# Hybrid block: differential attention, gated retention and an MLP

A Trainium2 kernel in raw Bass, and a series of changes to it. Each change is traced through the code, then its result is given.

The kernel runs differential attention over eight heads, gated retention over four, their merge, and an MLP in eight blocks. Most matrix products are built from rounded high parts and their remainders: Pool splits weight tiles from the two-slot `raw` ring, while ScalarE and VectorE split activations. PE fills projection banks, transpose banks and score banks in PSUM; ScalarE rounds, exponentiates and sums squares, and VectorE computes remainders, row maxima and norms. Results of the two branches go through DRAM scratch and return for the merge. Named semaphores with cumulative counts order all of this, and a `Tally` per engine and name supplies the value for most waits of PE, ScalarE and VectorE, with a per-trip term inside loops.

## The inputs

The reference program's inputs, by name, type and shape:

~~~text
x: float32 [1, 1024, 1024]
meta_tokens: float32 [16, 1024]
norm_mix_g: float32 [1, 1024]
w_in: float32 [1, 1024, 11264]
da_lambda_q1: float32 [1, 64]
da_lambda_k1: float32 [1, 64]
da_lambda_q2: float32 [1, 64]
da_lambda_k2: float32 [1, 64]
da_head_g: float32 [1, 128]
w_proj_da: float32 [1, 1024, 1024]
w_proj_ret: float32 [1, 2048, 1024]
w_out: float32 [1, 1024, 1024]
norm_mlp_g: float32 [1, 1024]
w_up: float32 [1, 1024, 4096]
w_down: float32 [1, 4096, 1024]
final_norm_g: float32 [1024]
~~~

## The kernel

This version passes the check below. Parts that the changes do not touch are left out, as marked.

~~~python
import math
from contextlib import ExitStack, contextmanager
import numpy as np
import concourse.bass as bass
from concourse import mybir
F32 = mybir.dt.float32
F32R = mybir.dt.float32r
I32 = mybir.dt.int32
ALU = mybir.AluOpType
ACT = mybir.ActivationFunctionType
AX_X = mybir.AxisListType.X
P = 128
D = 1024
KT = D // P
META = 16
SEQ = 1024
L = META + SEQ
TT = SEQ // P
PAD = P - META
LP = PAD + L
BANK = 512
HALF = SEQ // 2
EPS = 1e-6
MAP_ORIGIN = 16512
MAP_SIZE = 53000
DA_HEADS = 8
DH = 64
LAM_INIT = 0.8 - 0.6 * math.exp(-0.3 * 0)
DA_SCALE = DH ** -0.5
RET_HEADS = 4
RDK = D // RET_HEADS
RDV = 2 * D // RET_HEADS
DKT = RDK // P
DVT = RDV // P
FF = 4 * D
FF_BLOCK = 4
N_BLOCKS = FF // P // FF_BLOCK
KV_PARTS = [(0, META + 3 * P), (META + 3 * P, META + 6 * P), (META + 6 * P, L)]
KV_TILES = [(0, 4), (4, 7), (7, 9)]
Q_PARTS = [(META, META + HALF), (META + HALF, L)]
T_DA = 3 * DA_HEADS
T_RET = 12 * RET_HEADS
T_RPROJ = 4 * RET_HEADS
T_RING = T_DA + T_RET + T_RPROJ + KT + 2 * KT + KT
T_ALL = T_RING + N_BLOCKS * 2 * FF_BLOCK
class Tally:
    def __init__(self):
        self.n, self.turn, self.per = 0, None, 0
    def next(self, k=1):
        self.n += k
        return self.value()
    def value(self, back=0):
        v = self.n - back
        assert v > 0
        return v if self.turn is None else self.turn * self.per + v
    def value16(self):
        v = 16 * self.n
        assert v > 0
        return v if self.turn is None else self.turn * (16 * self.per) + v
class Tallies:
    def __init__(self):
        self.of = {}
    def __getitem__(self, name):
        return self.of.setdefault(name, Tally())
# ... lines 65 to 83 left out
CONST_IN = 16 * 5
DA_TURN = {
# ... lines 86 to 89 left out
}
RET_TURN = {
    "w_split": 12, "w_used": 12, "proj_full": 30, "proj_hi": 10, "proj_free0": 15, "proj_free1": 15,
    "tr_full": 20, "tr_hi": 12, "tr_free0": 10, "tr_free1": 10, "sk_full": 9, "k_hi": 8,
    "k_ready": 8, "st_full": 8, "st_free": 8, "s_hi": 8, "s_ready": 8, "p_mul": 8, "p_hi": 8,
    "p_ready": 8, "o_full": 8, "o_sq": 8, "o_free": 8, "g_sig": 8, "ry_out0": 4, "ry_out1": 4,
    "g_out0": 4, "g_out1": 4, "dve": 96, "dec": 1,
}
MLP_TURN = {
    "w_split": 8, "w_used": 8, "proj_full": 24, "proj_free0": 12, "proj_free1": 12,
    "f_sq": 8, "f_hi": 8, "f_lo": 8,
}
SIGNALS = {
    "const_in": "a constant is in", "x_a": "meta tokens or a tile of the first four is in",
    "x_b": "a tile of the last four is in", "raw_in0": "a weight tile is in", "raw_in1": "",
    "y_out0": "attention output is stored", "y_out1": "", "ry_out0": "retention output is stored",
    "ry_out1": "", "g_out0": "retention gate is stored", "g_out1": "",
    "y_in0": "a branch's tile (or its gate) is back", "y_in1": "", "h_in": "tokens are in h2",
    "fin_in": "the final gain is in", "out0": "a result tile is stored", "out1": "",
    "w_hi": "Pool rounded a weight tile", "w_split": "Pool split a weight tile",
    "w_used": "PE is done with a weight tile",
    "proj_full": "PE filled a projection bank", "proj_hi": "ScalarE rounded a projection bank",
    "proj_free0": "a projection bank has been read", "proj_free1": "",
    "tr_full": "PE filled a transpose bank", "tr_hi": "ScalarE rounded a transpose bank",
    "tr_free0": "a transpose bank has been read", "tr_free1": "",
    "pads": "VectorE cleared zero columns", "lam": "lambda's exponents are there",
    "lam_e": "and their exponentials", "diag": "diag(1 / rms) of a group of token tiles is there",
    "act": "ScalarE wrote a sum of squares", "dve": "VectorE wrote what it reads next",
    "sc_full": "PE filled a bank of scores", "sc_free": "VectorE read a bank of scores",
    "nb": "minus the rows' maxima are there", "expd": "exponentials and their sum are there",
    "a_ready": "the two maps are combined", "pv_full": "PE summed the values",
    "pv_low": "ScalarE read the low half of that sum", "pv_free": "VectorE read the high half",
    "y_ready": "four query tiles are normalised",
    "dec": "this head's decay is in `dec`", "sk_full": "PE wrote scores and keys by token",
    "k_hi": "ScalarE rounded the decayed keys", "k_ready": "their rest is there too",
    "st_full": "PE wrote a chunk's k^T v", "st_free": "VectorE added it to the state",
    "s_hi": "ScalarE rounded the state", "s_ready": "its rest is there too",
    "p_mul": "VectorE decayed the scores", "p_hi": "ScalarE rounded them",
    "p_ready": "their rest is there too", "o_full": "PE wrote a chunk's output",
    "o_sq": "ScalarE summed its squares", "o_free": "VectorE normalised it",
    "g_sig": "the gate's sigmoid is there",
    "y_mul": "a retention tile is gated", "y_hi": "ScalarE rounded a branch's tile",
    "y_split": "its rest is there too", "gated": "VectorE gated or added half a tile of `acc`",
    "mrg_hi": "ScalarE rounded a quarter of `acc`", "mrg_lo": "its rest is there too",
    "f_sq": "VectorE squared the hidden features", "f_hi": "ScalarE rounded them",
    "f_lo": "their rest is there too", "fin": "a result tile is normalised",
}
def key_pieces(i):
    n = META + P * (i + 1)
    return [(k, min(k + BANK, n)) for k in range(0, n, BANK)]
def block_groups(i):
    return [(k, min(k + 4, i + 2)) for k in range(0, i + 2, 4)]
def build(nc, t):
    ctx = ExitStack()
    with ctx:
        ctx.enter_context(nc.sbuf_tensor("map", [P, MAP_SIZE], F32))
        def at(name, offset, shape, dtype=F32):
            size = int(np.prod(shape))
            assert offset + size <= MAP_SIZE, (name, offset + size)
            return nc.alloc_sbuf_tensor_at(name, [P, *shape], dtype, offset=MAP_ORIGIN + 4 * offset)
        class Area:
            def __init__(self, start):
                self.at = start
            def take(self, name, shape, dtype=F32):
                here = self.at
                self.at += (int(np.prod(shape)) + 7) // 8 * 8
                return at(name, here, shape, dtype)
        keep = Area(0)
        ident = keep.take("ident", [P])
        ident_r = keep.take("ident_r", [P], F32R)
        vecs = keep.take("vecs", [2 * KT + 1])
        lamv = keep.take("lamv", [4, DH])
# ... lines 162 to 194 left out
        k_hi = a.take("k_hi", [2, L], F32R)
        k_lo = a.take("k_lo", [2, L], F32R)
        v_da = a.take("v_da", [2, 9, 2, P], F32R)
        at_hi = a.take("at_hi", [9, P], F32R)
        at_lo = a.take("at_lo", [9, P], F32R)
        z = a.take("z", [2, 2, LP])
        bias = a.take("bias", [L])
        vt = a.take("vt", [LP])
        y_low = a.take("y_low", [2, P])
        y_q = a.take("y_q", [4, P])
        y_st = a.take("y_st", [2, BANK])
        junk1 = a.take("junk1", [P])
        a = Area(work)
        rq_hi = a.take("rq_hi", [DKT, SEQ], F32R)
        rq_lo = a.take("rq_lo", [DKT, SEQ], F32R)
        rk_hi = a.take("rk_hi", [DKT, LP], F32R)
        rk_lo = a.take("rk_lo", [DKT, LP], F32R)
        rv_hi = a.take("rv_hi", [9, RDV], F32R)
        rv_lo = a.take("rv_lo", [9, RDV], F32R)
        kt_hi = a.take("kt_hi", [RDK], F32R)
        kt_lo = a.take("kt_lo", [RDK], F32R)
        s_hi = a.take("s_hi", [DKT, RDV], F32R)
        s_lo = a.take("s_lo", [DKT, RDV], F32R)
        p_hi = a.take("p_hi", [P], F32R)
        p_lo = a.take("p_lo", [P], F32R)
        state = a.take("state", [DKT, RDV])
        p_f = a.take("p_f", [P])
        o_n = a.take("o_n", [2, RDV])
        junk3 = a.take("junk3", [RDV])
        rvt = a.take("rvt", [LP])
        ry_st = a.take("ry_st", [2, DVT, P])
        sg = a.take("sg", [BANK])
        g_st = a.take("g_st", [2, BANK])
        a = Area(work)
        y_hi = a.take("y_hi", [KT, SEQ], F32R)
        y_lo = a.take("y_lo", [KT, SEQ], F32R)
        acc = a.take("acc", [KT, SEQ])
        y_in = a.take("y_in", [2, SEQ])
        g_in = a.take("g_in", [2, SEQ])
        gate = at("gate", a.at - 2 * SEQ, [2, BANK])
        h2 = at("h2", u_at, [TT, D])
        wd_hi = at("wd_hi", u_at + 8192, [FF_BLOCK, D], F32R)
        wd_lo = at("wd_lo", u_at + 8192 + 4096, [FF_BLOCK, D], F32R)
        f_at = work + 2 * KT * SEQ
        f_hi = at("f_hi", f_at, [FF_BLOCK, SEQ], F32R)
        f_lo = at("f_lo", f_at + 4096, [FF_BLOCK, SEQ], F32R)
        a = Area(f_at + 8192)
        o_st = a.take("o_st", [2, BANK])
        diag2 = a.take("diag2", [TT, P])
        f_r = a.take("f_r", [2, BANK])
        f_s = a.take("f_s", [2, BANK])
        g_fin = at("g_fin", work, [D])
        out_st = at("out_st", work + D, [2, D])
        psum = ctx.enter_context(nc.psum_tensor("psum", [P, 8, BANK], F32))
        PROJ, TR, SC, PV = 0, 2, 4, 6
        SK, ST, OUT = 4, 5, 7
        S = {name: ctx.enter_context(nc.semaphore(name)) for name in SIGNALS}
        block = ctx.enter_context(nc.Block())
        @block.sync
        def _(sp):
            for i in range(2):
                sp.dma_start(raw[:, i, :], t["w"][i]).then_inc(S[f"raw_in{i}"], 16)
            with sp.Fori(1, T_ALL // 2) as pair:
                for i in range(2):
                    sp.wait_ge(S["w_split"], pair * 2 + i - 1)
                    sp.dma_start(raw[:, i, :], t["w"][pair * 2 + i]).then_inc(S[f"raw_in{i}"], 16)
        @block.gpsimd
        def _(pool):
            def split(slot, landed, n, hi, lo, apart=True):
                pool.wait_ge(S[f"raw_in{slot}"], landed)
                if apart:
                    pool.nop(nofuse=True)
                nc.gpsimd.tensor_copy(hi, raw[:, slot, :]).then_inc(S["w_hi"], 1)
                pool.wait_ge(S["w_hi"], n)
                nc.gpsimd.tensor_tensor(lo, raw[:, slot, :], hi.bitcast(F32), ALU.subtract)\
                    .then_inc(S["w_split"], 1)
            for i in range(2):
                split(i, 16, i + 1, w_hi[:, i, :], w_lo[:, i, :], apart=False)
            with pool.Fori(1, T_RING // 2) as pair:
                for i in range(2):
                    pool.wait_ge(S["w_used"], pair * 2 + i - 1)
                    split(i, pair * 16 + 16, pair * 2 + i + 1, w_hi[:, i, :], w_lo[:, i, :])
            def mlp_block(b, first):
                n0 = T_RING + (0 if first else 8 * b)
                for j in range(8):
                    if j < 4:
                        back = 2 if (first or j >= 2) else 6
                        hi, lo = w_hi[:, j % 2, :], w_lo[:, j % 2, :]
                    else:
                        back = 8
                        hi, lo = wd_hi[:, j - 4, :], wd_lo[:, j - 4, :]
                    if first:
                        pool.wait_ge(S["w_used"], T_RING + j + 1 - back)
                        split(j % 2, 16 * ((T_RING + j) // 2 + 1), T_RING + j + 1, hi, lo,
                              apart=False)
                    else:
                        pool.wait_ge(S["w_used"], b * 8 + (T_RING + j + 1 - back))
                        split(j % 2, b * 64 + 16 * ((T_RING + j) // 2 + 1),
                              b * 8 + (T_RING + j + 1), hi, lo)
            mlp_block(0, True)
            with pool.Fori(1, N_BLOCKS) as b:
                mlp_block(b, False)
        @block.tensor
        def _(pe):
            seen = Tallies()
            turn = [0, 0, 0]
            def product(out, st_hi, st_lo, mv_hi, mv_lo, first, last):
                nc.tensor.matmul(out, st_hi, mv_hi, start=first, stop=False)
                nc.tensor.matmul(out, st_hi, mv_lo, start=False, stop=False)
                return nc.tensor.matmul(out, st_lo, mv_hi, start=False, stop=last)
            def next_weights():
                pe.wait_ge(S["w_split"], seen["w_split"].next())
            def take_proj():
                b = turn[0] % 2
                turn[0] += 1
                free = seen[f"proj_free{b}"]
                if free.n:
                    pe.wait_ge(S[f"proj_free{b}"], free.value())
                free.next()
                return PROJ + b
# ... lines 315 to 322 left out
            def project(slot, mv_h, mv_l, part, first_use, between=None):
                c0, c1 = part
                b = take_proj()
                for k in range(KT):
# ... lines 327 to 331 left out
                    if first_use and k == 0:
                        mm.then_inc(S["w_used"], first_use)
                    nc.tensor.matmul(psum[:, b, 0:c1 - c0], w_hi[:, slot, cols], mv_l[:, k, c0:c1],
                                     start=False, stop=False)
# ... lines 336 to 338 left out
            def all_free(name):
                for b in range(2):
                    pe.wait_ge(S[f"{name}{b}"], seen[f"{name}{b}"].value())
# ... lines 342 to 361 left out
            def da_group(g):
                if g in (0, 3, 6):
                    next_weights()
                    tile[0] += 1
                first = 1 if g in (0, 3, 6) and tile[0] > 1 else 0
                part = KV_PARTS[g % 3] if g < 6 else Q_PARTS[g - 6]
                project((tile[0] - 1) % 2, u_hi, u_lo, part, first)
# ... lines 369 to 401 left out
            def da_turn_y():
                pe.wait_ge(S["y_ready"], seen["y_ready"].next())
                b = take_tr()
                for j in range(4):
                    mm = nc.tensor.transpose(psum[:, b, j * P:(j + 1) * P], y_q[:, j, :], ident[:, :])
                mm.then_inc(S["tr_full"], 1)
# ... lines 408 to 456 left out
            def ret_turn_y(c):
                pe.wait_ge(S["o_free"], seen["o_free"].value())
                b = take_tr()
                for j in range(DVT):
                    mm = nc.tensor.transpose(psum[:, b, j * P:(j + 1) * P],
                                             o_n[:, c % 2, j * P:(j + 1) * P], ident[:, :])
                mm.then_inc(S["tr_full"], 1)
# ... lines 464 to 478 left out
            def ret_state(c):
                pe.wait_ge(S["k_ready"], seen["k_ready"].next())
                if seen["st_free"].n:
                    pe.wait_ge(S["st_free"], seen["st_free"].value())
                seen["st_free"].next()
                for d in range(DKT):
                    cols = slice(d * P, (d + 1) * P)
                    mm = product(psum[:, ST + d, :], kt_hi[:, cols], kt_lo[:, cols],
                                 rv_hi[:, c + 1, :], rv_lo[:, c + 1, :], True, True)
                mm.then_inc(S["st_full"], 1)
# ... lines 489 to 529 left out
                    def middle(c=c):
                        ret_out(c)
                        if c < TT - 1:
                            ret_state(c)
# ... lines 534 to 537 left out
            def operand_ready(n):
                pe.wait_ge(S["y_split"], seen["y_split"].next(n))
# ... lines 540 to 561 left out
            HALVES = [(0, HALF), (HALF, SEQ)]
# ... lines 563 to 575 left out
            def turn_o(g):
                last = (turn[0] - 1 - g) % 2
                b = take_tr()
                for j in range(4):
                    mm = nc.tensor.transpose(psum[:, b, j * P:(j + 1) * P],
                                             o_st[:, last, j * P:(j + 1) * P], ident[:, :])
                mm.then_inc(S["tr_full"], 1)
            def out_group(m, half, late=True):
                project(m % 2, y_hi, y_lo, HALVES[half], 1 - half)
                if late:
                    b = turn[0] % 2
                    pe.wait_ge(S[f"proj_free{b}"], seen[f"proj_free{b}"].value())
                    turn_o(1)
# ... lines 589 to 599 left out
            all_free("tr_free")
            pe.wait_ge(S["diag"], 3)
            for half in range(2):
                for m in range(KT):
                    b = take_tr()
                    for j in range(4):
                        mm = nc.tensor.matmul(psum[:, b, j * P:(j + 1) * P],
                                              h2[:, 4 * half + j, m * P:(m + 1) * P],
                                              diag2[:, 4 * half + j, :], start=True, stop=True)
                    mm.then_inc(S["tr_full"], 1)
            all_free("tr_free")
            def mlp(first):
                for j in range(FF_BLOCK):
                    next_weights()
                    for half in range(2):
                        n = (1 if first or j else 4) if half == 0 else 0
                        project(j % 2, y_hi, y_lo, HALVES[half], n)
                pe.wait_ge(S["f_lo"], seen["f_lo"].next(2 * FF_BLOCK))
                pe.wait_ge(S["w_split"], seen["w_split"].next(FF_BLOCK))
                for tok in range(TT):
                    for half in range(2):
                        b = take_proj()
                        out = slice(half * BANK, (half + 1) * BANK)
                        for k in range(FF_BLOCK):
# ... lines 624 to 626 left out
                            if (tok, half, k) == (0, 0, 0):
                                mm.then_inc(S["w_used"], 1)
                            nc.tensor.matmul(psum[:, b, :], f_hi[:, k, st], wd_lo[:, k, out],
                                             start=False, stop=False)
                            mm = nc.tensor.matmul(psum[:, b, :], f_lo[:, k, st], wd_hi[:, k, out],
                                                  start=False, stop=k == FF_BLOCK - 1)
                        mm.then_inc(S["proj_full"], 1)
            mlp(True)
            with seen.loop(pe, N_BLOCKS - 1, MLP_TURN):
                mlp(False)
        @block.scalar
        def _(act):
            seen = Tallies()
            turn = [0, 0]
            def wait(name, k=1):
                act.wait_ge(S[name], seen[name].next(k))
            def bank_proj():
                b = turn[0] % 2
                turn[0] += 1
                seen["proj_full"].next()
                seen[f"proj_free{b}"].next()
                return PROJ + b
            def bank_tr():
                b = turn[1] % 2
                turn[1] += 1
                seen["tr_full"].next()
                seen[f"tr_free{b}"].next()
                return TR + b
            def filled(name):
                act.wait_ge(S[name], seen[name].value())
            def free(b):
                return S[f"proj_free{b}" if b < TR else f"tr_free{b - TR}"]
            def step(ins):
                ins.then_inc(S["act"], 1)
                seen["act"].next()
            def settle():
                act.wait_ge(S["act"], seen["act"].value())
# ... lines 664 to 666 left out
            for dst, src in ((ident[:, :], t["ident"]), (bias[:, :], t["dist"]), (vecs[:, :], t["vecs"]),
                             (lamv[:, :, :], t["lamv"]), (decay[:, :, :], t["decay"])):
                act.dma_start(dst, src).then_inc(S["const_in"], 16)
            act.dma_start(x_meta[0:META, :], t["meta"]).then_inc(S["x_a"], 16)
            for j in range(TT):
                act.dma_start(x_in[:, j, :], t["x"][j * P:(j + 1) * P, :])\
                    .then_inc(S["x_a" if j < 4 else "x_b"], 16)
            act.wait_ge(S["pads"], 1)
            act.wait_ge(S["const_in"], CONST_IN)
            act.wait_ge(S["x_a"], 5 * 16)
            step(nc.scalar.activation(junk0[0:META, :], x_meta[0:META, :], ACT.Square,
                                      accum_out=ss[0:META, 0:1]))
            for part in range(2):
                if part:
                    act.wait_ge(S["x_b"], 4 * 16)
                for j in range(4 * part, 4 * part + 4):
                    settle()
                    step(nc.scalar.activation(junk0[:, :], x_in[:, j, :], ACT.Square,
                                              accum_out=ss[:, j + 1:j + 2]))
            act.wait_ge(S["lam"], 1)
            nc.scalar.activation(lam[:, 2:4], lam[:, 0:2], ACT.Exp).then_inc(S["lam_e"], 1)
            def norm_turned(g0, dst, c0, groups):
                for m in groups:
                    b = bank_tr()
                    filled("tr_full")
                    nc.scalar.activation(dst[:, m, c0:c0 + BANK], psum[:, b, :], ACT.Copy,
                                         scale=vecs[:, g0 + m:g0 + m + 1]).then_inc(S["tr_hi"], 1)
            norm_turned(0, u_hi, META, range(KT))
            b = bank_tr()
# ... lines 696 to 713 left out
            def da_values(part, p):
                b = bank_tr()
                filled("tr_full")
                t0, t1 = KV_TILES[part]
                nc.scalar.activation(v_da[:, p, t0:t1, 0, :],
                                     psum[:, b, 0:(t1 - t0) * P].rearrange("p (t n) -> p t n", n=P),
                                     ACT.Copy).then_inc(S["tr_hi"], 1)
            def da_turned(s):
                for g0, g1 in block_groups(s % TT):
                    b = bank_tr()
                    filled("tr_full")
                    nc.scalar.activation(at_hi[:, g0:g1, :],
                                         psum[:, b, 0:(g1 - g0) * P].rearrange("p (t n) -> p t n", n=P),
                                         ACT.Copy).then_inc(S["tr_hi"], 1)
# ... lines 728 to 742 left out
            def da_exp(s):
                wait("nb")
                nk = META + P * (s % TT + 1)
                for c in range(2):
                    zc = z[:, s % 2, c, PAD:PAD + nk]
                    nc.scalar.activation(zc, zc, ACT.Exp, bias=nb[:, c:c + 1], scale=DA_SCALE,
                                         accum_out=sums[:, s % 2, c:c + 1]).then_inc(S["expd"], 1)
            def da_low(s):
                wait("pv_full")
                nc.scalar.activation(y_low[:, s % 2, :], psum[:, PV + s % 2, P:2 * P], ACT.Copy,
                                     scale=rec[:, s % 2, 0:1]).then_inc(S["pv_low"], 1)
# ... lines 754 to 782 left out
            def ret_values(m, part):
                b = bank_tr()
                filled("tr_full")
                t0, t1 = KV_TILES[part]
                nc.scalar.activation(rv_hi[:, t0:t1, m * P:(m + 1) * P],
                                     psum[:, b, 0:(t1 - t0) * P].rearrange("p (t n) -> p t n", n=P),
                                     ACT.Copy).then_inc(S["tr_hi"], 1)
            def ret_hi(dst):
                b = bank_proj()
                filled("proj_full")
                nc.scalar.activation(dst, psum[:, b, 0:dst.shape[-1]], ACT.Copy)\
                    .then_inc(S["proj_hi"], 1)
            def ret_keys(head):
                nc.scalar.activation(kt_hi[:, :], psum[:, SK, P:P + RDK], ACT.Copy,
                                     scale=dec[:, P + 1:P + 2]).then_inc(S["k_hi"], 1)
            def ret_state():
                wait("st_free")
                nc.scalar.activation(s_hi[:, :, :], state[:, :, :], ACT.Copy).then_inc(S["s_hi"], 1)
            def ret_y(head, c):
                b = bank_tr()
                filled("tr_full")
# ... lines 804 to 814 left out
            with seen.loop(act, RET_HEADS, RET_TURN) as head:
# ... lines 816 to 833 left out
                for d in range(DKT):
                    for part in range(2):
                        ret_hi(rq_hi[:, d, part * HALF:(part + 1) * HALF])
                wait("dec")
                wait("sk_full")
                ret_keys(head)
                ret_state()
                for c in range(TT):
                    wait("p_mul")
                    seen["sk_full"].next()
                    nc.scalar.activation(p_hi[:, :], p_f[:, :], ACT.Copy).then_inc(S["p_hi"], 1)
                    if c < TT - 1:
                        ret_keys(head)
                    wait("o_full")
                    nc.scalar.activation(junk3[:, :], psum[:, OUT, :], ACT.Square,
                                         scale=dec[:, P:P + 1],
                                         accum_out=ss[:, c % 2:c % 2 + 1]).then_inc(S["o_sq"], 1)
                    if c < TT - 1:
                        ret_state()
                    b = bank_proj()
                    filled("proj_full")
                    nc.scalar.activation(sg[:, :], psum[:, b, :], ACT.Sigmoid).then_inc(S["g_sig"], 1)
                    act.wait_ge(free(b), seen[f"proj_free{b}"].value())
                    m, half = c // 2, c % 2
                    act.dma_start(t["gr"][head, :, m, half * HALF:(half + 1) * HALF], g_st[:, c % 2, :])\
                        .then_inc(S[f"g_out{c % 2}"], 16)
                    seen[f"g_out{c % 2}"].next()
                    if c:
# ... lines 862 to 867 left out
            def load(n):
                slot = n % 2
                if n >= 2:
                    act.wait_ge(S["y_split"], n - 1)
                act.dma_start(y_in[:, slot, :], t["yr"][n // 4, :, n % 4, :]).then_inc(S[f"y_in{slot}"], 16)
                act.dma_start(g_in[:, slot, :], t["gr"][n // 4, :, n % 4, :]).then_inc(S[f"y_in{slot}"], 16)
            def load_da(n):
                k = n - 16
                act.wait_ge(S["y_split"], n - 1)
                act.dma_start(y_in[:, n % 2, :], t["yd"][k]).then_inc(S[f"y_in{n % 2}"], 16)
            base_proj = seen["proj_full"].n
            def split_ret(n):
                if n + 1 < 16:
                    load(n + 1)
                wait("y_mul")
                if n >= 8:
                    act.wait_ge(S["proj_full"], base_proj + 16 * (n // 4 - 1))
                nc.scalar.activation(y_hi[:, n % 8, :], y_in[:, n % 2, :], ACT.Copy)\
                    .then_inc(S["y_hi"], 1)
            load(0)
            for n in range(4):
# ... lines 889 to 954 left out
            def store_out(j):
                act.wait_ge(S["fin"], j + 1)
                act.dma_start(t["out"][0, j * P:(j + 1) * P, :], out_st[:, j % 2, :])\
                    .then_inc(S[f"out{j % 2}"], 16)
# ... lines 959 to 971 left out
        def _(dve):
# ... lines 973 to 976 left out
            def wait(name, k=1):
                dve.wait_ge(S[name], seen[name].next(k))
            def bank_proj():
                b = turn[0] % 2
                turn[0] += 1
                seen["proj_full"].next()
                seen[f"proj_free{b}"].next()
                return PROJ + b
            def bank_tr():
                b = turn[1] % 2
                turn[1] += 1
                seen["tr_full"].next()
                seen[f"tr_free{b}"].next()
                return TR + b
            def filled(name):
                dve.wait_ge(S[name], seen[name].value())
            def free(b):
                return S[f"proj_free{b}" if b < TR else f"tr_free{b - TR}"]
            def link(ins):
                ins.then_inc(S["dve"], 1)
                dve.wait_ge(S["dve"], seen["dve"].next())
# ... lines 998 to 1008 left out
            def low(dst, b, hi, n):
                src = psum[:, b, 0:n]
                if len(dst.shape) == 3:
                    src = src.rearrange("p (t n) -> p t n", n=P)
                return nc.vector.tensor_tensor(dst, src, hi.bitcast(F32), ALU.subtract)
# ... lines 1014 to 1025 left out
            for part in range(2):
# ... lines 1027 to 1031 left out
                for j in range(4 * part, 4 * part + 4):
                    last = nc.vector.tensor_scalar(diag0[:, j, :], ident[:, :], rs[:, j + 1:j + 2], None,
                                                   ALU.mult)
                last.then_inc(S["diag"], 1)
            def norm_turned(g0, hi, lo, c0):
                for m in range(KT):
                    b = bank_tr()
                    wait("tr_hi")
                    nc.vector.scalar_tensor_tensor(lo[:, m, c0:c0 + BANK], psum[:, b, :],
                                                   vecs[:, g0 + m:g0 + m + 1],
# ... lines 1042 to 1044 left out
            b = bank_tr()
            wait("tr_hi")
            for m in range(KT):
                last = nc.vector.scalar_tensor_tensor(u_lo[:, m, 0:META], psum[:, b, m * META:(m + 1) * META],
                                                      vecs[:, m:m + 1], u_hi[:, m, 0:META].bitcast(F32),
                                                      ALU.mult, ALU.subtract)
            last.then_inc(free(b), 1)
            norm_turned(0, u_hi, u_lo, META + BANK)
            for par in range(2):
                nc.vector.memset(z[:, par, 0, 0:PAD], 0.0)
            nc.vector.memset(vt[:, 0:PAD], 0.0).then_inc(S["pads"], 1)
            def da_group(g, p):
                b = bank_proj()
                if g < 3:
                    return
                wait("proj_hi")
                c0, c1 = KV_PARTS[g - 3] if g < 6 else ((g - 6) * HALF, (g - 5) * HALF)
                hi, lo = (k_hi, k_lo) if g < 6 else (q_hi, q_lo)
                low(lo[:, p, c0:c1], b, hi[:, p, c0:c1], c1 - c0).then_inc(free(b), 1)
            def da_values(part, p):
                b = bank_tr()
                wait("tr_hi")
                t0, t1 = KV_TILES[part]
                low(v_da[:, p, t0:t1, 1, :], b, v_da[:, p, t0:t1, 0, :], (t1 - t0) * P)\
                    .then_inc(free(b), 1)
            def da_logits(s):
                i = s % TT
                if i == 0:
                    link(nc.vector.tensor_scalar(bias[:, :], bias[:, :], 0.5, None, ALU.mult))
                pieces = key_pieces(i)
                for c in range(2):
                    for j, (k0, k1) in enumerate(pieces):
                        b = SC + turn[2] % 2
                        turn[2] += 1
                        wait("sc_full")
                        off = k0 + P * (TT - 1 - i)
                        dve.nop(nofuse=True)
                        nc.vector.tensor_tensor_reduce(z[:, s % 2, c, PAD + k0:PAD + k1], psum[:, b, 0:k1 - k0],
                                                       bias[:, off:off + k1 - k0], 1.0, -3e38,
                                                       ALU.add, ALU.max, mx[:, c, j:j + 1])\
                            .then_inc(S["sc_free"], 1)
                        seen["sc_free"].next()
                dve.wait_ge(S["sc_free"], seen["sc_free"].value())
                link(nc.vector.tensor_reduce(mxc[:, :], mx[:, :, 0:len(pieces)], AX_X, ALU.max))
                nc.vector.tensor_scalar(nb[:, :], mxc[:, :], -DA_SCALE, None, ALU.mult).then_inc(S["nb"], 1)
                seen["nb"].next()
            def da_turned(s):
                for g0, g1 in block_groups(s % TT):
                    b = bank_tr()
                    wait("tr_hi")
                    low(at_lo[:, g0:g1, :], b, at_hi[:, g0:g1, :], (g1 - g0) * P).then_inc(free(b), 1)
            def da_combine(s):
                par = s % 2
                wait("expd", 2)
                link(nc.vector.reciprocal(rec[:, par, :], sums[:, par, :]))
                link(nc.vector.tensor_scalar(cf, sums[:, par, 0:1], neglam, rec[:, par, 1:2],
                                             ALU.mult, ALU.mult))
                nk = META + P * (s % TT + 1)
                z0, z1 = z[:, par, 0, PAD:PAD + nk], z[:, par, 1, PAD:PAD + nk]
                nc.vector.scalar_tensor_tensor(z0, z1, cf, z0, ALU.mult, ALU.add).then_inc(S["a_ready"], 1)
            def da_y(s):
                j = s % 4
                wait("pv_low")
                seen["pv_free"].next()
                nc.vector.scalar_tensor_tensor(y_q[:, j, :], psum[:, PV + s % 2, 0:P], rec[:, s % 2, 0:1],
                                               y_low[:, s % 2, :], ALU.mult, ALU.add)\
                    .then_inc(S["pv_free"], 1)
                dve.wait_ge(S["pv_free"], seen["pv_free"].value())
                link(nc.vector.tensor_tensor_reduce(junk1[:, :], y_q[:, j, :], y_q[:, j, :], 1.0, 0.0,
                                                    ALU.mult, ALU.add, ss[:, j:j + 1]))
                if j == 3:
                    rsqrt(0, 4, P)
                    for j in range(4):
                        last = nc.vector.tensor_scalar(y_q[:, j, :], y_q[:, j, :], rs[:, j:j + 1], None,
                                                       ALU.mult)
                    last.then_inc(S["y_ready"], 1)
            def da_step(s, prev=True, more=True):
                i = s % TT
                da_logits(s)
# ... lines 1124 to 1154 left out
            def ret_values(m, part):
                b = bank_tr()
                wait("tr_hi")
                t0, t1 = KV_TILES[part]
                cols = slice(m * P, (m + 1) * P)
                low(rv_lo[:, t0:t1, cols], b, rv_hi[:, t0:t1, cols], (t1 - t0) * P).then_inc(free(b), 1)
            def ret_low(hi, lo):
                b = bank_proj()
                wait("proj_hi")
                low(lo, b, hi, lo.shape[-1]).then_inc(free(b), 1)
            def ret_keys(head):
                wait("k_hi")
                nc.vector.scalar_tensor_tensor(kt_lo[:, :], psum[:, SK, P:P + RDK], dec[:, P + 1:P + 2],
                                               kt_hi[:, :].bitcast(F32), ALU.mult, ALU.subtract)\
                    .then_inc(S["k_ready"], 1)
            def ret_state(head, first):
                wait("st_full")
                flat = state[:, :, :].rearrange("p d n -> p (d n)")
                src = psum[:, ST:ST + DKT, :].rearrange("p d n -> p (d n)")
                if first:
                    ins = nc.vector.tensor_copy(flat, src)
                else:
                    ins = nc.vector.scalar_tensor_tensor(flat, flat, dec[:, P + 2:P + 3], src,
                                                         ALU.mult, ALU.add)
                seen["st_free"].next()
                ins.then_inc(S["st_free"], 1)
                wait("s_hi")
                nc.vector.tensor_tensor(s_lo[:, :, :], state[:, :, :], s_hi[:, :, :].bitcast(F32),
                                        ALU.subtract).then_inc(S["s_ready"], 1)
            with seen.loop(dve, RET_HEADS, RET_TURN) as head:
                nc.vector.tensor_copy(dec[:, :], decay[:, head, :]).then_inc(S["dec"], 1)
                seen["dec"].next()
                dve.wait_ge(S["dec"], seen["dec"].value())
                late = []
                for m in range(DVT):
# ... lines 1190 to 1208 left out
                for c in range(TT):
                    wait("sk_full")
                    nc.vector.tensor_tensor(p_f[:, :], psum[:, SK, 0:P], dec[:, 0:P], ALU.mult)\
                        .then_inc(S["p_mul"], 1)
                    wait("p_hi")
                    nc.vector.tensor_tensor(p_lo[:, :], p_f[:, :], p_hi[:, :].bitcast(F32), ALU.subtract)\
                        .then_inc(S["p_ready"], 1)
                    if c < TT - 1:
                        ret_keys(head)
                    wait("o_sq")
                    rsqrt(c % 2, c % 2 + 1, RDV)
                    nc.vector.tensor_scalar(o_n[:, c % 2, :], psum[:, OUT, :], dec[:, P:P + 1],
                                            rs[:, c % 2:c % 2 + 1], ALU.mult, ALU.mult)\
                        .then_inc(S["o_free"], 1)
                    if c < TT - 1:
                        ret_state(head, False)
                    b = bank_proj()
                    wait("g_sig")
                    out = seen[f"g_out{c % 2}"]
                    dve.wait_ge(S[f"g_out{c % 2}"], out.value16())
                    out.next()
                    nc.vector.tensor_tensor(g_st[:, c % 2, :], psum[:, b, :], sg[:, :], ALU.mult)\
                        .then_inc(free(b), 1)
                    bank_tr()
                dve.wait_ge(S["o_free"], seen["o_free"].next(TT))
            for slot in range(2):
                dve.wait_ge(S[f"ry_out{slot}"], 16 * (1 + 4 * RET_HEADS))
                dve.wait_ge(S[f"g_out{slot}"], seen[f"g_out{slot}"].value16())
            def split_ret(n):
                slot = n % 2
                dve.wait_ge(S[f"y_in{slot}"], 32 * (n // 2 + 1))
                nc.vector.tensor_tensor(y_in[:, slot, :], y_in[:, slot, :], g_in[:, slot, :], ALU.mult)\
                    .then_inc(S["y_mul"], 1)
                split_low(n)
            def split_low(n):
                wait("y_hi")
                nc.vector.tensor_tensor(y_lo[:, n % 8, :], y_in[:, n % 2, :], y_hi[:, n % 8, :].bitcast(F32),
                                        ALU.subtract).then_inc(S["y_split"], 1)
            def ret_add(hr, g):
                m, half = g // 2, g % 2
# ... lines 1249 to 1253 left out
                else:
                    dve.wait_ge(free(b), seen[f"proj_free{b}"].value(1))
                    nc.vector.tensor_tensor(a, a, psum[:, b, :], ALU.add).then_inc(free(b), 1)
            for n in range(4):
# ... lines 1258 to 1264 left out
            def gate_wait(b):
                dve.wait_ge(free(b), seen[f"proj_free{b}"].value())
            for m in range(KT):
                for half in range(2):
                    b = bank_proj()
                    gate_wait(b)
                    a = acc[:, m, half * HALF:(half + 1) * HALF]
                    nc.vector.tensor_tensor(a, a, gate[:, half, :], ALU.mult).then_inc(S["gated"], 1)
                    seen["gated"].next()
                split_low(16 + m)
# ... lines 1275 to 1341 left out
def feature_tiles(w):
    k, m = w.shape
    return w.reshape(k // P, P, m // P, P).transpose(2, 1, 0, 3).reshape(m // P, P, k)
# ... lines 1345 to 1371 left out
def distance_table():
    q, k = np.arange(P)[:, None] + META + SEQ - P, np.arange(L)[None, :]
    return np.where(k <= q, (k - q) / DA_SCALE, -1e30).astype(np.float32)
def kernel(x, meta_tokens, norm_mix_g, w_in, da_lambda_q1, da_lambda_k1, da_lambda_q2, da_lambda_k2,
# ... lines 1376 to 1395 left out
    for name, a in np_in.items():
        a = np.ascontiguousarray(a)
        arrays[f"in_{name}"] = a
        t[name] = nc.dram_tensor(f"in_{name}", a.shape, mybir.dt.from_np(a.dtype), kind="ExternalInput").ap()
    t["out"] = nc.dram_tensor("out_0", (1, SEQ, D), F32, kind="ExternalOutput").ap()
    t["yd"] = nc.dram_tensor("y_da_scratch", (DA_HEADS, P, SEQ), F32, kind="Internal").ap()
    t["yr"] = nc.dram_tensor("y_ret_scratch", (RET_HEADS, P, DVT, SEQ), F32, kind="Internal").ap()
    t["gr"] = nc.dram_tensor("gate_scratch", (RET_HEADS, P, DVT, SEQ), F32, kind="Internal").ap()
# ... lines 1404 to 1407 left out
~~~

## The check

Each version is built for the chip and then run in the instruction-level simulator with its race detector on. The run must end, and the outputs must be finite and agree with the reference within bounds. A version can fail by a data race (a PSUM bank conflict among them), a semaphore race, a deadlock, NaN or inf, wrong values, a read of memory that it has not written, or a refusal by the build. The simulator fills memory that was never written with NaN and refuses most reads of bytes that still belong to an earlier tile.

## Change 1, to the kernel above

~~~diff
--- before.py
+++ after.py
@@ -21,8 +21,6 @@
 BANK = 512
 HALF = SEQ // 2
 EPS = 1e-6
-MAP_ORIGIN = 16512
-MAP_SIZE = 53000
 DA_HEADS = 8
 DH = 64
 LAM_INIT = 0.8 - 0.6 * math.exp(-0.3 * 0)
@@ -99,41 +97,6 @@
     "w_split": 8, "w_used": 8, "proj_full": 24, "proj_free0": 12, "proj_free1": 12,
     "f_sq": 8, "f_hi": 8, "f_lo": 8,
 }
-SIGNALS = {
-    "const_in": "a constant is in", "x_a": "meta tokens or a tile of the first four is in",
-    "x_b": "a tile of the last four is in", "raw_in0": "a weight tile is in", "raw_in1": "",
-    "y_out0": "attention output is stored", "y_out1": "", "ry_out0": "retention output is stored",
-    "ry_out1": "", "g_out0": "retention gate is stored", "g_out1": "",
-    "y_in0": "a branch's tile (or its gate) is back", "y_in1": "", "h_in": "tokens are in h2",
-    "fin_in": "the final gain is in", "out0": "a result tile is stored", "out1": "",
-    "w_hi": "Pool rounded a weight tile", "w_split": "Pool split a weight tile",
-    "w_used": "PE is done with a weight tile",
-    "proj_full": "PE filled a projection bank", "proj_hi": "ScalarE rounded a projection bank",
-    "proj_free0": "a projection bank has been read", "proj_free1": "",
-    "tr_full": "PE filled a transpose bank", "tr_hi": "ScalarE rounded a transpose bank",
-    "tr_free0": "a transpose bank has been read", "tr_free1": "",
-    "pads": "VectorE cleared zero columns", "lam": "lambda's exponents are there",
-    "lam_e": "and their exponentials", "diag": "diag(1 / rms) of a group of token tiles is there",
-    "act": "ScalarE wrote a sum of squares", "dve": "VectorE wrote what it reads next",
-    "sc_full": "PE filled a bank of scores", "sc_free": "VectorE read a bank of scores",
-    "nb": "minus the rows' maxima are there", "expd": "exponentials and their sum are there",
-    "a_ready": "the two maps are combined", "pv_full": "PE summed the values",
-    "pv_low": "ScalarE read the low half of that sum", "pv_free": "VectorE read the high half",
-    "y_ready": "four query tiles are normalised",
-    "dec": "this head's decay is in `dec`", "sk_full": "PE wrote scores and keys by token",
-    "k_hi": "ScalarE rounded the decayed keys", "k_ready": "their rest is there too",
-    "st_full": "PE wrote a chunk's k^T v", "st_free": "VectorE added it to the state",
-    "s_hi": "ScalarE rounded the state", "s_ready": "its rest is there too",
-    "p_mul": "VectorE decayed the scores", "p_hi": "ScalarE rounded them",
-    "p_ready": "their rest is there too", "o_full": "PE wrote a chunk's output",
-    "o_sq": "ScalarE summed its squares", "o_free": "VectorE normalised it",
-    "g_sig": "the gate's sigmoid is there",
-    "y_mul": "a retention tile is gated", "y_hi": "ScalarE rounded a branch's tile",
-    "y_split": "its rest is there too", "gated": "VectorE gated or added half a tile of `acc`",
-    "mrg_hi": "ScalarE rounded a quarter of `acc`", "mrg_lo": "its rest is there too",
-    "f_sq": "VectorE squared the hidden features", "f_hi": "ScalarE rounded them",
-    "f_lo": "their rest is there too", "fin": "a result tile is normalised",
-}
 def key_pieces(i):
     n = META + P * (i + 1)
     return [(k, min(k + BANK, n)) for k in range(0, n, BANK)]
@@ -142,11 +105,14 @@
 def build(nc, t):
     ctx = ExitStack()
     with ctx:
-        ctx.enter_context(nc.sbuf_tensor("map", [P, MAP_SIZE], F32))
+        def sem(name):
+            return ctx.enter_context(nc.semaphore(name))
+        base = ctx.enter_context(nc.sbuf_tensor("map", [P, 53000], F32))
+        origin = 16512
         def at(name, offset, shape, dtype=F32):
             size = int(np.prod(shape))
-            assert offset + size <= MAP_SIZE, (name, offset + size)
-            return nc.alloc_sbuf_tensor_at(name, [P, *shape], dtype, offset=MAP_ORIGIN + 4 * offset)
+            assert offset + size <= 53000, (name, offset + size)
+            return nc.alloc_sbuf_tensor_at(name, [P, *shape], dtype, offset=origin + 4 * offset)
         class Area:
             def __init__(self, start):
                 self.at = start
@@ -204,6 +170,7 @@
         y_q = a.take("y_q", [4, P])
         y_st = a.take("y_st", [2, BANK])
         junk1 = a.take("junk1", [P])
+        print("P1", a.at)
         a = Area(work)
         rq_hi = a.take("rq_hi", [DKT, SEQ], F32R)
         rq_lo = a.take("rq_lo", [DKT, SEQ], F32R)
@@ -225,6 +192,7 @@
         ry_st = a.take("ry_st", [2, DVT, P])
         sg = a.take("sg", [BANK])
         g_st = a.take("g_st", [2, BANK])
+        print("P3", a.at)
         a = Area(work)
         y_hi = a.take("y_hi", [KT, SEQ], F32R)
         y_lo = a.take("y_lo", [KT, SEQ], F32R)
@@ -232,6 +200,7 @@
         y_in = a.take("y_in", [2, SEQ])
         g_in = a.take("g_in", [2, SEQ])
         gate = at("gate", a.at - 2 * SEQ, [2, BANK])
+        print("P4", a.at)
         h2 = at("h2", u_at, [TT, D])
         wd_hi = at("wd_hi", u_at + 8192, [FF_BLOCK, D], F32R)
         wd_lo = at("wd_lo", u_at + 8192 + 4096, [FF_BLOCK, D], F32R)
@@ -245,10 +214,15 @@
         f_s = a.take("f_s", [2, BANK])
         g_fin = at("g_fin", work, [D])
         out_st = at("out_st", work + D, [2, D])
+        print("P5", a.at)
         psum = ctx.enter_context(nc.psum_tensor("psum", [P, 8, BANK], F32))
         PROJ, TR, SC, PV = 0, 2, 4, 6
         SK, ST, OUT = 4, 5, 7
-        S = {name: ctx.enter_context(nc.semaphore(name)) for name in SIGNALS}
+        class Named(dict):
+            def __missing__(self, name):
+                self[name] = sem(name)
+                return self[name]
+        S = Named()
         block = ctx.enter_context(nc.Block())
         @block.sync
         def _(sp):
@@ -644,7 +618,6 @@
                 b = turn[0] % 2
                 turn[0] += 1
                 seen["proj_full"].next()
-                seen[f"proj_free{b}"].next()
                 return PROJ + b
             def bank_tr():
                 b = turn[1] % 2
@@ -1230,7 +1203,6 @@
                     nc.vector.tensor_tensor(g_st[:, c % 2, :], psum[:, b, :], sg[:, :], ALU.mult)\
                         .then_inc(free(b), 1)
                     bank_tr()
-                dve.wait_ge(S["o_free"], seen["o_free"].next(TT))
             for slot in range(2):
                 dve.wait_ge(S[f"ry_out{slot}"], 16 * (1 + 4 * RET_HEADS))
                 dve.wait_ge(S[f"g_out{slot}"], seen[f"g_out{slot}"].value16())
~~~

The change creates semaphores on first use, writes the map's constants inline, adds prints, and drops ScalarE's `proj_free` count in `bank_proj` and VectorE's closing `o_free` wait in each retention head. Two things are to be checked: whether ScalarE's wait on `free(b)` before storing `g_st` still names the increment for that tile, and whether VectorE's next write of `dec` stays ordered behind all its readers.

In each retention chunk ScalarE calls `b = bank_proj()`, waits with `filled("proj_full")`, issues the sigmoid into `sg`, then runs `act.wait_ge(free(b), seen[f"proj_free{b}"].value())` and stores `g_st[:, c % 2, :]`. VectorE writes that slot after `wait("g_sig")`, and its product adds the one `free(b)` increment for this fill. `bank_proj` no longer counts the fill, so the value asked for is reached by earlier fills alone. PE's `take_proj` waited for those before it filled the bank, so `proj_full` already implies them and the wait holds nothing.

In head 0 at `c = 0` the sequencer can issue the store while the sigmoid runs. VectorE cannot begin its product before `g_sig`, so the DMA takes 512 columns per partition of slot 0 ahead of their first write. A chip could store stale bytes as the gate.

VectorE's `wait("o_sq")` covers ScalarE's last read of `dec`, but with the closing `o_free` wait gone VectorE has no wait for its own last read of `dec` before the next copy. That copy belongs to the second head, so the store of unwritten `g_st` is met first.

Verdict: it reads memory that it has not written, or goes out of bounds.

Result: the version read memory that it had not written, or went out of bounds.

~~~text
RuntimeError: Attempt to read data for sbuf tensor g_st_99 (id: 57) accessed memory that's uninitialized
~~~

## Change 2, to the kernel above

This one passes the check and is taken as given; a later change starts from it.

~~~diff
--- before.py
+++ after.py
@@ -142,11 +142,14 @@
 def build(nc, t):
     ctx = ExitStack()
     with ctx:
-        ctx.enter_context(nc.sbuf_tensor("map", [P, MAP_SIZE], F32))
+        def sem(name):
+            return ctx.enter_context(nc.semaphore(name))
+        base = ctx.enter_context(nc.sbuf_tensor("map", [P, 53000], F32))
+        origin = 16512
         def at(name, offset, shape, dtype=F32):
             size = int(np.prod(shape))
-            assert offset + size <= MAP_SIZE, (name, offset + size)
-            return nc.alloc_sbuf_tensor_at(name, [P, *shape], dtype, offset=MAP_ORIGIN + 4 * offset)
+            assert offset + size <= 53000, (name, offset + size)
+            return nc.alloc_sbuf_tensor_at(name, [P, *shape], dtype, offset=origin + 4 * offset)
         class Area:
             def __init__(self, start):
                 self.at = start
~~~

## Change 3, on top of change 2

~~~diff
--- before.py
+++ after.py
@@ -21,8 +21,6 @@
 BANK = 512
 HALF = SEQ // 2
 EPS = 1e-6
-MAP_ORIGIN = 16512
-MAP_SIZE = 53000
 DA_HEADS = 8
 DH = 64
 LAM_INIT = 0.8 - 0.6 * math.exp(-0.3 * 0)
@@ -99,41 +97,6 @@
     "w_split": 8, "w_used": 8, "proj_full": 24, "proj_free0": 12, "proj_free1": 12,
     "f_sq": 8, "f_hi": 8, "f_lo": 8,
 }
-SIGNALS = {
-    "const_in": "a constant is in", "x_a": "meta tokens or a tile of the first four is in",
-    "x_b": "a tile of the last four is in", "raw_in0": "a weight tile is in", "raw_in1": "",
-    "y_out0": "attention output is stored", "y_out1": "", "ry_out0": "retention output is stored",
-    "ry_out1": "", "g_out0": "retention gate is stored", "g_out1": "",
-    "y_in0": "a branch's tile (or its gate) is back", "y_in1": "", "h_in": "tokens are in h2",
-    "fin_in": "the final gain is in", "out0": "a result tile is stored", "out1": "",
-    "w_hi": "Pool rounded a weight tile", "w_split": "Pool split a weight tile",
-    "w_used": "PE is done with a weight tile",
-    "proj_full": "PE filled a projection bank", "proj_hi": "ScalarE rounded a projection bank",
-    "proj_free0": "a projection bank has been read", "proj_free1": "",
-    "tr_full": "PE filled a transpose bank", "tr_hi": "ScalarE rounded a transpose bank",
-    "tr_free0": "a transpose bank has been read", "tr_free1": "",
-    "pads": "VectorE cleared zero columns", "lam": "lambda's exponents are there",
-    "lam_e": "and their exponentials", "diag": "diag(1 / rms) of a group of token tiles is there",
-    "act": "ScalarE wrote a sum of squares", "dve": "VectorE wrote what it reads next",
-    "sc_full": "PE filled a bank of scores", "sc_free": "VectorE read a bank of scores",
-    "nb": "minus the rows' maxima are there", "expd": "exponentials and their sum are there",
-    "a_ready": "the two maps are combined", "pv_full": "PE summed the values",
-    "pv_low": "ScalarE read the low half of that sum", "pv_free": "VectorE read the high half",
-    "y_ready": "four query tiles are normalised",
-    "dec": "this head's decay is in `dec`", "sk_full": "PE wrote scores and keys by token",
-    "k_hi": "ScalarE rounded the decayed keys", "k_ready": "their rest is there too",
-    "st_full": "PE wrote a chunk's k^T v", "st_free": "VectorE added it to the state",
-    "s_hi": "ScalarE rounded the state", "s_ready": "its rest is there too",
-    "p_mul": "VectorE decayed the scores", "p_hi": "ScalarE rounded them",
-    "p_ready": "their rest is there too", "o_full": "PE wrote a chunk's output",
-    "o_sq": "ScalarE summed its squares", "o_free": "VectorE normalised it",
-    "g_sig": "the gate's sigmoid is there",
-    "y_mul": "a retention tile is gated", "y_hi": "ScalarE rounded a branch's tile",
-    "y_split": "its rest is there too", "gated": "VectorE gated or added half a tile of `acc`",
-    "mrg_hi": "ScalarE rounded a quarter of `acc`", "mrg_lo": "its rest is there too",
-    "f_sq": "VectorE squared the hidden features", "f_hi": "ScalarE rounded them",
-    "f_lo": "their rest is there too", "fin": "a result tile is normalised",
-}
 def key_pieces(i):
     n = META + P * (i + 1)
     return [(k, min(k + BANK, n)) for k in range(0, n, BANK)]
@@ -207,6 +170,7 @@
         y_q = a.take("y_q", [4, P])
         y_st = a.take("y_st", [2, BANK])
         junk1 = a.take("junk1", [P])
+        print("P1", a.at)
         a = Area(work)
         rq_hi = a.take("rq_hi", [DKT, SEQ], F32R)
         rq_lo = a.take("rq_lo", [DKT, SEQ], F32R)
@@ -228,6 +192,7 @@
         ry_st = a.take("ry_st", [2, DVT, P])
         sg = a.take("sg", [BANK])
         g_st = a.take("g_st", [2, BANK])
+        print("P3", a.at)
         a = Area(work)
         y_hi = a.take("y_hi", [KT, SEQ], F32R)
         y_lo = a.take("y_lo", [KT, SEQ], F32R)
@@ -235,6 +200,7 @@
         y_in = a.take("y_in", [2, SEQ])
         g_in = a.take("g_in", [2, SEQ])
         gate = at("gate", a.at - 2 * SEQ, [2, BANK])
+        print("P4", a.at)
         h2 = at("h2", u_at, [TT, D])
         wd_hi = at("wd_hi", u_at + 8192, [FF_BLOCK, D], F32R)
         wd_lo = at("wd_lo", u_at + 8192 + 4096, [FF_BLOCK, D], F32R)
@@ -248,10 +214,15 @@
         f_s = a.take("f_s", [2, BANK])
         g_fin = at("g_fin", work, [D])
         out_st = at("out_st", work + D, [2, D])
+        print("P5", a.at)
         psum = ctx.enter_context(nc.psum_tensor("psum", [P, 8, BANK], F32))
         PROJ, TR, SC, PV = 0, 2, 4, 6
         SK, ST, OUT = 4, 5, 7
-        S = {name: ctx.enter_context(nc.semaphore(name)) for name in SIGNALS}
+        class Named(dict):
+            def __missing__(self, name):
+                self[name] = sem(name)
+                return self[name]
+        S = Named()
         block = ctx.enter_context(nc.Block())
         @block.sync
         def _(sp):
@@ -266,7 +237,7 @@
             def split(slot, landed, n, hi, lo, apart=True):
                 pool.wait_ge(S[f"raw_in{slot}"], landed)
                 if apart:
-                    pool.nop(nofuse=True)
+                    pool.wait_ge(S["w_hi"], 1)
                 nc.gpsimd.tensor_copy(hi, raw[:, slot, :]).then_inc(S["w_hi"], 1)
                 pool.wait_ge(S["w_hi"], n)
                 nc.gpsimd.tensor_tensor(lo, raw[:, slot, :], hi.bitcast(F32), ALU.subtract)\
~~~

The change replaces `SIGNALS` with semaphores made on first lookup, removes the map constants, adds prints, and replaces Pool's `nop` in `split` with a wait on `w_hi`. Two things are to be checked: whether each semaphore made by `Named` is shared by all engines and lives until the block closes, and whether `w_hi` has reached 1 wherever `split` waits for it.

Printed uses are subscripts such as `S["w_split"]`, so the first lookup of a name runs `__missing__`, stores the semaphore in the one dictionary `S`, and later lookups in any engine body return that object. `sem` enters it in `ctx`, not in a loop's `with`, so a semaphore first named inside `sp.Fori` is not given back when that loop ends. `ctx` unwinds at the end of `with ctx:`, below the last engine body, so no number is handed out twice while the engine bodies are built. The old `S` raised an error for any name outside `SIGNALS`, so the names in use lie among its 68, and a NeuronCore has 256 semaphores, of which some are reserved.

Pool's first two splits pass `apart=False`; each increments `w_hi` and waits for `n` equal to 1 and 2. `w_hi` is therefore 2 before the first `pool.Fori`, whose thresholds `pair * 2 + i + 1` count on from there without a reset. `pool.wait_ge(S["w_hi"], 1)` is true at every arrival and cannot stall. The waits on `w_used` and `raw_in` still precede it on Pool's queue, and `at` already uses literals in place of the removed constants.

Verdict: it passes the check.

Result: the version passed the check.

## Change 4, on top of change 3

~~~diff
--- before.py
+++ after.py
@@ -237,7 +237,7 @@
             def split(slot, landed, n, hi, lo, apart=True):
                 pool.wait_ge(S[f"raw_in{slot}"], landed)
                 if apart:
-                    pool.wait_ge(S["w_hi"], 1)
+                    pool.nop(nofuse=True)
                 nc.gpsimd.tensor_copy(hi, raw[:, slot, :]).then_inc(S["w_hi"], 1)
                 pool.wait_ge(S["w_hi"], n)
                 nc.gpsimd.tensor_tensor(lo, raw[:, slot, :], hi.bitcast(F32), ALU.subtract)\
@@ -1052,7 +1052,7 @@
                         turn[2] += 1
                         wait("sc_full")
                         off = k0 + P * (TT - 1 - i)
-                        dve.nop(nofuse=True)
+                        dve.wait_ge(S["pads"], 2)
                         nc.vector.tensor_tensor_reduce(z[:, s % 2, c, PAD + k0:PAD + k1], psum[:, b, 0:k1 - k0],
                                                        bias[:, off:off + k1 - k0], 1.0, -3e38,
                                                        ALU.add, ALU.max, mx[:, c, j:j + 1])\
~~~

The change restores the `nop` in `split` and, in `da_logits`, replaces VectorE's `nop` with a wait for `pads` to reach 2. Two things are to be checked: whether `pads` receives two increments that do not depend on `da_logits` passing this wait, and whether the waits on `sc_full` and `pads` before `tensor_tensor_reduce` form a sequence that the build accepts.

`act.wait_ge(S["pads"], 1)` stands ahead of ScalarE's first square, and so ahead of its first `tr_hi`. VectorE waits for `tr_hi` in `norm_turned` before it reaches `nc.vector.memset(vt[:, 0:PAD], 0.0).then_inc(S["pads"], 1)`. The increment that releases ScalarE therefore comes before this memset's, and the memset supplies a second. `da_logits` is defined below the memset, so each of its calls lies later in VectorE's program. The first increment precedes the squares and the second needs normalised tokens; neither needs a score. Counts only rise, so 2 stays reached for all heads and pieces.

`wait("sc_full")` still precedes the read of `psum[:, b, 0:k1 - k0]`, and the added wait carries the constant 2. The retention loop already places two waits directly before a VectorE instruction: `wait("g_sig")`, then the wait on `g_out`, both with per-trip values. By the Trainium skill, "PSUM — Partial Sum Buffer", a nop executes on the sequencer and marks no completion, so dropping this one gives up no order. In `split` the `raw_in` wait stays ahead of the restored nop on Pool's queue.

Verdict: it passes the check.

Result: the version passed the check.

## Change 5, on top of change 3

~~~diff
--- before.py
+++ after.py
@@ -234,16 +234,14 @@
                     sp.dma_start(raw[:, i, :], t["w"][pair * 2 + i]).then_inc(S[f"raw_in{i}"], 16)
         @block.gpsimd
         def _(pool):
-            def split(slot, landed, n, hi, lo, apart=True):
+            def split(slot, landed, n, hi, lo):
                 pool.wait_ge(S[f"raw_in{slot}"], landed)
-                if apart:
-                    pool.wait_ge(S["w_hi"], 1)
                 nc.gpsimd.tensor_copy(hi, raw[:, slot, :]).then_inc(S["w_hi"], 1)
                 pool.wait_ge(S["w_hi"], n)
                 nc.gpsimd.tensor_tensor(lo, raw[:, slot, :], hi.bitcast(F32), ALU.subtract)\
                     .then_inc(S["w_split"], 1)
             for i in range(2):
-                split(i, 16, i + 1, w_hi[:, i, :], w_lo[:, i, :], apart=False)
+                split(i, 16, i + 1, w_hi[:, i, :], w_lo[:, i, :])
             with pool.Fori(1, T_RING // 2) as pair:
                 for i in range(2):
                     pool.wait_ge(S["w_used"], pair * 2 + i - 1)
@@ -259,8 +257,7 @@
                         hi, lo = wd_hi[:, j - 4, :], wd_lo[:, j - 4, :]
                     if first:
                         pool.wait_ge(S["w_used"], T_RING + j + 1 - back)
-                        split(j % 2, 16 * ((T_RING + j) // 2 + 1), T_RING + j + 1, hi, lo,
-                              apart=False)
+                        split(j % 2, 16 * ((T_RING + j) // 2 + 1), T_RING + j + 1, hi, lo)
                     else:
                         pool.wait_ge(S["w_used"], b * 8 + (T_RING + j + 1 - back))
                         split(j % 2, b * 64 + 16 * ((T_RING + j) // 2 + 1),
~~~

The change removes the `apart` argument from `split`, and with it the wait on `w_hi` between the `raw_in` wait and the `tensor_copy`. Two things are to be checked: whether the build can encode the loops' waits on `w_used` and `raw_in` directly before the `tensor_copy`, and whether each write of `hi` stays ordered behind the earlier reads of that slot.

In `pool.Fori` the waits use `pair * 2 + i - 1` for `w_used` and `pair * 16 + 16` for `raw_in`. The `tensor_copy` behind them has fixed operands, since `slot` is the Python integer 0 or 1, so `pair` enters only the waits. VectorE's retention loop already has this form: `wait("g_sig")` and `dve.wait_ge(S[f"g_out{c % 2}"], out.value16())`, both with a per-trip term, stand directly before `tensor_tensor`. The removed wait asked `w_hi` for 1, and the first two splits had raised it to 2, so it never held anything back.

Tile 2 goes into slot 0 and waits for `w_used` 1; tile 3 goes into slot 1 and waits for 2. PE adds `w_used` on the first group of the following tile, and the Trainium skill, "TensorE: Matmul & The Clock Gate", has matmuls complete in program order, so the old tile's reads are over. Pool's own read of `hi` is the subtraction that increments `w_split`, and PE's `next_weights` waited for that before using the tile. Both readers of a slot have finished before its next `tensor_copy`, and the wait for `n` still orders the subtraction behind the copy.

Verdict: it passes the check.

Result: the version passed the check.
